# A change to a kernel

A Trainium2 kernel in raw Bass. Each change is traced through the code before it is run; then its result is given, and at the end why.

## The inputs

From the reference program:

~~~python
D_MODEL = 1024
BATCH = 1
SEQ = 256
DEPTH = 1
DEC_BATCH = 8
DEC_SEQ = 1
PAST_LEN = 2048
PAGE_SIZE = 128
HEAD_DIM = 64
ATT_HEADS = 8
ATT_W = ATT_HEADS * HEAD_DIM
MEM_HEADS = 4
MEM_W = MEM_HEADS * HEAD_DIM
CONV_W = D_MODEL // 4
MIX_W = ATT_W + CONV_W + MEM_W
PROJ_W = 3 * ATT_W + MEM_W + 3 * CONV_W
N_MEM = 256
CONV_K = 3
MOBA_BLOCK = 256
MOBA_TOPK = 3
Q_BLOCK = 128
N_EXPERTS = 32
TOP_K = 4
D_FF = D_MODEL
SWIGLU_LIMIT = 7.0
SWIGLU_ALPHA = 1.702
EXPERT_BLOCK = 128
LN_EPS = 1e-5
DN_ALPHA = (2 * DEPTH) ** 0.25
DN_BETA = (8 * DEPTH) ** -0.25
kernel_name = 'moba_shortconv_memxattn_moe_step'
~~~

The reference program's inputs, by name, type and shape:

~~~text
x_prompt: float32 [1, 256, 1024]
x_sample: float32 [8, 1, 1024]
cache_k: float32 [1, 160, 128, 8, 64]
cache_v: float32 [1, 160, 128, 8, 64]
cache_mem_k: float32 [1, 8, 256, 4, 64]
cache_mem_v: float32 [1, 8, 256, 4, 64]
state_conv: float32 [1, 8, 2, 256]
page_table: int32 [8, 16]
mem_prompt: float32 [1, 256, 1024]
w_in: float32 [1, 1024, 2560]
w_mem_kv: float32 [1, 1024, 512]
w_conv: float32 [1, 3, 256]
g_mix: float32 [1, 1024]
w_out: float32 [1, 1024, 1024]
ln1_g: float32 [1, 1024]
ln1_b: float32 [1, 1024]
w_router: float32 [1, 1024, 32]
b_router: float32 [1, 32]
w_gate_up: float32 [1, 32, 1024, 2048]
b_gate_up: float32 [1, 32, 2048]
w_down: float32 [1, 32, 1024, 1024]
b_down: float32 [1, 32, 1024]
ln2_g: float32 [1, 1024]
ln2_b: float32 [1, 1024]
~~~

## The kernel

This version passes the check below. Parts that the changes do not touch are left out, as marked.

~~~python
from contextlib import ExitStack
import concourse.bass as bass
from concourse import mybir
ALU = mybir.AluOpType
ACT = mybir.ActivationFunctionType
AX = mybir.AxisListType
F32 = mybir.dt.float32
BF16 = mybir.dt.bfloat16
I32 = mybir.dt.int32
U32 = mybir.dt.uint32
BIG = 1.0e30
PARTS = 128
# ... lines 13 to 19 left out
def layer_kernel(nc, x_prompt, x_sample, cache_k, cache_v, cache_mem_k, cache_mem_v, state_conv, page_table,
# ... lines 21 to 50 left out
    HALF = D // 2
# ... lines 52 to 65 left out
    with ctx:
# ... lines 67 to 90 left out
        bank = [ctx.enter_context(nc.psum_tensor(f"bank{i}", [PARTS, 512], F32))[:, :] for i in range(8)]
# ... lines 92 to 190 left out
        ident = const(PARTS)
# ... lines 192 to 285 left out
        pt_copied, pv_ready, o_copied = sem("unit_turned_copied"), sem("unit_pv"), sem("unit_out_copied")
# ... lines 287 to 292 left out
        l_ready, sm_max, sm_exp = sem("score_rows"), sem("softmax_max"), sem("softmax_exp")
# ... lines 294 to 334 left out
        NU = len(units)
# ... lines 336 to 363 left out
        def _(sp):
# ... lines 365 to 380 left out
            sp.dma_start(ln1_gain, ln1_g[0][None, :].broadcast_to([PARTS, D])).then_inc(ln1_in, 16)
            sp.dma_start(ln1_bias, ln1_b[0][None, :].broadcast_to([PARTS, D])).then_inc(ln1_in, 16)
# ... lines 383 to 385 left out
            sp.wait_ge(pv_ready, NU)
# ... lines 387 to 400 left out
            sp.dma_start(ln2_gain, ln2_g[0][None, :].broadcast_to([PARTS, D])).then_inc(ln2_in, 16)
            sp.dma_start(ln2_bias, ln2_b[0][None, :].broadcast_to([PARTS, D])).then_inc(ln2_in, 16)
# ... lines 403 to 441 left out
            sp.wait_ge(gu_used, last_no * KC + 4)
            sp.dma_start(bias_down, b_down[0]).then_inc(down_bias_in, 16)
            for c in range(2):
                sp.wait_ge(y_ready, c + 1)
                sp.dma_start(y_prompt[0, c * PARTS:(c + 1) * PARTS, :], x_rows[:, c, :]).then_inc(out_done, 16)
            sp.wait_ge(y_ready, 3)
            sp.dma_start(y_sample[:, 0, :], x_rows[0:NS, 2, :]).then_inc(out_done, 16)
            sp.wait_ge(out_done, 16 * 4)
            sp.wait_ge(rows_stored, 16 * 6)
            sp.wait_ge(conv_stored, 16 * 2)
        @block.tensor
        def _(pe):
            def tile_wait(i):
                if i >= 4:
                    pe.wait_ge(tile_copied, i - 3)
            def copied(t):
                pe.wait_ge(tile_copied, tile_no[t] + 1)
            def spread(b):
                if b == 1:
                    pe.wait_ge(page_rows_ready, 1)
                if b >= 2:
                    pe.wait_ge(front_scored, b - 1)
                    pe.wait_ge(query_kept, b - 1)
                pe.matmul(bank[6 + b % 2][:, :], row_pick(b), q_new, start=True, stop=True).then_inc(qb_ready, 1)
            def row_pick(b):
                return ident[0:NS, b:b + 1].broadcast_to([NS, PARTS])
            pe.wait_ge(consts_made, IDENT_MADE)
            pe.wait_ge(consts_made, PAGE_HOT_MADE)
            pe.wait_ge(page_f_ready, 1)
            pe.matmul(bank[7][:, 0:NS], page_hot, page_nos, start=True, stop=True).then_inc(page_spread, 1)
            for i, (kind, n) in enumerate(tiles):
                out = bank[i % 4]
                tile_wait(i)
                if kind == "small":
                    if n == 0:
                        pe.wait_ge(smalls_in, 48)
                        last = pe.transpose(out[:, 0:KC], stage[0:KC, 0:PARTS], ident[0:KC, 0:KC])
                    elif n == 1:
                        for j in range(2):
                            last = pe.transpose(out[:, j * 3:j * 3 + 3], stage[0:3, 256 + j * 128:384 + j * 128], ident[0:3, 0:3])
                    else:
                        for j in range(2):
                            last = pe.transpose(out[:, j * 16:j * 16 + 16], stage[0:16, 512 + j * 128:640 + j * 128],
                                                ident[0:16, 0:16])
                elif kind == "xt":
                    pe.wait_ge(x_in, 32)
                    for c in range(3):
                        rows = PARTS if c < 2 else NS
                        last = pe.transpose(out[:, c * PARTS:c * PARTS + rows],
                                            x_rows[0:rows, c, n * PARTS:(n + 1) * PARTS], ident[0:rows, 0:rows])
                elif kind == "proj":
                    pe.wait_ge(w_q_in if n < CK else w_k_in if n < CV else w_v_in if n < CM else w_m_in if n < CC else w_ch_in, 16)
                    copied(("xt", KC - 1))
                    for k in range(KC):
                        w = w_in_a[:, k, n * PARTS:(n + 1) * PARTS] if n < 16 else \
                            w_in_b[:, k, (n - 16) * PARTS:(n - 15) * PARTS]
                        last = pe.matmul(out[:, 0:T], w, x_cols[:, k, :], start=(k == 0), stop=(k == KC - 1))
                elif kind == "mt":
                    pe.wait_ge(mem_in, 16)
                    for c in range(2):
                        last = pe.transpose(out[:, c * PARTS:(c + 1) * PARTS],
                                            mem_rows[:, c, n * PARTS:(n + 1) * PARTS], ident[:, :])
                elif kind == "mkv":
                    pe.wait_ge(w_mem_in, 16)
                    copied(("mt", KC - 1))
                    for k in range(KC):
                        last = pe.matmul(out[:, 0:NMEM], w_mem[:, k, n * PARTS:(n + 1) * PARTS], mem_x[:, k, :],
                                         start=(k == 0), stop=(k == KC - 1))
                elif kind in ("qs", "ks", "vs", "qms"):
                    first, chunks = {"qs": (CQ, 4), "ks": (CK, 4), "vs": (CV, 4), "qms": (CM, 2)}[kind]
                    copied(("proj", first + chunks - 1))
                    for j in range(chunks):
                        last = pe.transpose(out[0:NS, j * PARTS:(j + 1) * PARTS], p_cols[:, first + j, NP:T], ident[:, :])
                else:
                    copied(("mkv", 3))
                    for j in range(4):
                        src = mem_cols[:, j, n * PARTS:(n + 1) * PARTS] if kind == "mr" else \
                            p_cols[:, (CK if kind == "kr" else CV) + j, n * PARTS:(n + 1) * PARTS]
                        last = pe.transpose(out[:, j * PARTS:(j + 1) * PARTS], src, ident[:, :])
                last.then_inc(tile_ready, 1)
# ... lines 522 to 527 stand in the diff
                if i >= 2:
                    pe.wait_ge(exp_done, 2 * (i - 1))
                k = mem_cols[p:p + HD, h // 2, :] if mem else p_cols[p:p + HD, CK + h // 2, 0:NP]
                for c, (a, z) in enumerate(spans(mem)):
                    out = bank[i % 2][:, a:z]
                    q = p_cols[p:p + HD, (CM if mem else CQ) + h // 2, c * PARTS:(c + 1) * PARTS]
                    last = pe.matmul(out, q, k[:, 0:z - a], start=True, stop=mem)
                    if not mem:
                        if i == MHEADS:
                            pe.wait_ge(consts_made, EYES_MADE)
                        last = pe.matmul(out, head_slope_eye[:, h, :], dist[:, PARTS * (1 - c):NP], start=False, stop=True)
                last.then_inc(sc_ready, 1)
            def turn_probs(n):
                mem = units[n][0]
                pe.wait_ge(norm_done, n + 1)
                if n >= 1:
                    pe.wait_ge(pt_copied, n)
                blocks = [(0, 0), (0, 1), (1, 0), (1, 1)] if mem else [(0, 0), (0, 1), (1, 1)]
                for to, (g, c) in enumerate(blocks):
                    at_col = spans(mem)[c][0] + g * PARTS
                    last = pe.transpose(bank[2][:, to * PARTS:(to + 1) * PARTS], probs[:, n % 2, at_col:at_col + PARTS], ident[:, :])
                last.then_inc(pt_ready, 1)
            def unit_values(n):
                mem, h = units[n]
                p = HD * (h % 2)
                pe.wait_ge(pt_copied, n + 1)
                if n >= 2:
                    pe.wait_ge(o_copied, n - 1)
                out = bank[4][p:p + HD, (n % 2) * NP:(n % 2 + 1) * NP]
                for g in range(2):
                    v = mkv_rows[:, g, MW + h * HD:MW + (h + 1) * HD] if mem else v_rows[:, g, h * HD:(h + 1) * HD]
                    first = 0 if mem or g == 0 else PARTS
                    last = pe.matmul(out[:, first:NP], v, probs_t[:, n % 2, g * NP:(g + 1) * NP - first], start=(g == 0), stop=(g == 1))
                last.then_inc(pv_ready, 1)
            def turn_scores():
                pe.wait_ge(own_kept, 1)
                pe.wait_ge(front_scored, NS)
                pe.wait_ge(back_scored, NS)
                for g in range(PAGES):
                    last = pe.transpose(LOGIT_BANK[g // 4][0:ROWS, (g % 4) * PARTS:(g % 4 + 1) * PARTS], scores[:, g, :], ident[:, :])
                    if g % 4 == 3:
                        last.then_inc(l_ready, 1)
            pe.wait_ge(tile_copied, len(tiles))
            unit_scores(0)
# ... lines 572 to 582 stand in the diff
                    unit_values(i - 2)
            pe.wait_ge(o_copied, NU)
            pe.wait_ge(conv_done, 1)
            for j in range(2):
                last = pe.transpose(bank[4][0:CONV_ROWS, j * PARTS:(j + 1) * PARTS], p_cols[:, CC + j, NP - 2:T], ident[:, :])
            last.then_inc(conv_turned, 1)
            def memory_queries(i):
                if i >= 2:
                    pe.wait_ge(mem_scored, i - 1)
                for b in (2 * i, 2 * i + 1):
                    last = pe.matmul(MEM_BANK[i][:, (b % 2) * MW:(b % 2 + 1) * MW], row_pick(b), qm_new,
# ... lines 594 to 599 stand in the diff
                                    logits[:, g * PARTS:(g + 1) * PARTS], ident[0:ROWS, 0:ROWS])
            last.then_inc(ptt_ready, 1)
            pe.matmul(bank[5][0:NS, 320:320 + ROWS], po_spread, ident[0:ROWS, 0:ROWS], start=True, stop=True)\
                .then_inc(po_ready, 1)
            memory_queries(1)
            def out_proj(c, banks, halves=(0, 1)):
                rows = PARTS if c < 2 else NS
                for half in halves:
                    for j in range(KC):
                        last = pe.matmul(banks[half][0:rows, :], o_cols[:, j, c * PARTS:c * PARTS + rows],
                                         w_o[:, j, half * HALF:(half + 1) * HALF], start=(j == 0), stop=(j == KC - 1))
                if halves[-1] == 1:
                    last.then_inc(proj_ready, 1)
            def turn_x1(c):
                rows = PARTS if c < 2 else NS
                pe.wait_ge(x1_ready, c + 1)
                if c:
                    pe.wait_ge(x1t_copied, 2 * c)
                for k in range(KC):
                    last = pe.transpose(bank[2 + k // 4][:, (k % 4) * PARTS:(k % 4) * PARTS + rows],
                                        x_rows[0:rows, c, :].rearrange("t (p k) -> t k p", k=KC)[:, k, :], ident[0:rows, 0:rows])
                    if k % 4 == 3:
                        last.then_inc(x1t_ready, 1)
            def prompt_logits():
                pe.wait_ge(x1t_copied, 4)
                pe.wait_ge(router_in, 32)
                for k in range(KC):
                    grp = k % 4
                    last = pe.matmul(bank[0][32 * grp:32 * grp + E, 0:NP], w_r[:, k, :], o_cols[:, k, 0:NP],
                                     start=(k < 4), stop=(k >= 4))
                last.then_inc(lgt_ready, 1)
                pe.wait_ge(lgt_copied, 1)
                pe.wait_ge(inverse_ready, 2)
                for c in range(2):
                    last = pe.matmul(bank[4][:, c * E:(c + 1) * E], logit_parts[:, c * PARTS:(c + 1) * PARTS], sum_logits,
                                     start=True, stop=True)
                last.then_inc(lg_ready, 1)
            def square_sums():
                pe.wait_ge(sq_ready, 1)
                sections = ((OATT, 4, bank[4][:, 0:NP]), (OCONV, 2, bank[4][:, NP:2 * NP]), (OMEM, 2, bank[5][:, 0:NP]))
                for first, n, out in sections:
                    for j in range(n):
                        last = pe.matmul(out, ones, squares[:, first + j, :], start=(j == 0), stop=(j == n - 1))
                last.then_inc(ss_ready, 1)
            def turn_memory_scores():
                pe.wait_ge(mem_scored, NS // 2)
                pe.wait_ge(rt_ready, 1)
                for g in range(2):
                    last = pe.transpose(bank[4][0:MROWS, g * PARTS:(g + 1) * PARTS], mem_scores[:, g, :], ident[:, :])
                last.then_inc(mm_ready, 1)
            def turn_memory_probs():
                pe.wait_ge(mm_norm, 1)
                for g in range(2):
                    last = pe.transpose(bank[4][:, 256 + g * MROWS:256 + (g + 1) * MROWS],
                                        mem_probs[:, g * PARTS:(g + 1) * PARTS], ident[0:MROWS, 0:MROWS])
                last.then_inc(mmt_ready, 1)
            def memory_values():
                pe.wait_ge(mmt_copied, 1)
                pe.wait_ge(w_mem_in, 32)
                for b in range(NS):
                    grp, q = b % 4, b // 4
                    for g in range(2):
                        last = pe.matmul(bank[1][32 * grp:32 * grp + 32, q * MW:(q + 1) * MW], mem_pt[:, g, :],
                                         mem_v[:, b, g, :], start=(g == 0), stop=(g == 1))
                last.then_inc(mpv_done, 1)
            def memory_columns():
                pe.wait_ge(mom_ready, 1)
                for q in range(2):
                    for j in range(2):
                        last = pe.matmul(bank[5][:, 256 + j * NS + 4 * q:256 + j * NS + 4 * q + 4],
                                         mem_masked[:, q, j * PARTS:(j + 1) * PARTS], grp_sel, start=True, stop=True)
            pe.wait_ge(ptt_copied, 2)
            for b in range(NS):
                out = bank[6 + b % 2]
                cols = slice(32 * (b // 4), 32 * (b // 4) + 32)
                if b >= 2:
                    pe.wait_ge(om_ready, masked_count(b - 2))
                for g in range(PAGES):
                    if g % (PAGES // 2) == 0:
                        if g:
                            last.then_inc(unit_read, 1)
                        pe.wait_ge(ring_in[b % 2][g // (PAGES // 2)], ring_total(b))
                    grp = g % 4
                    last = pe.matmul(out[32 * grp:32 * grp + 32, :], scores[:, g, cols],
                                     ring[b % 2][:, g * AW:(g + 1) * AW], start=(g < 4), stop=False)
                last.then_inc(unit_read, 1)
                if b == 0:
                    pe.wait_ge(po_copied, 1)
                for grp in range(4):
                    part = slice(grp * PARTS, (grp + 1) * PARTS)
                    last = pe.matmul(out[32 * grp:32 * grp + 32, part], po_new[:, cols], v_new[:, part], start=False, stop=True)
                last.then_inc(pv_done, 1)
                if b == 0:
                    square_sums()
                    memory_queries(2)
                elif b == 1:
                    memory_queries(3)
                    pe.wait_ge(mix_ready, 1)
                    pe.wait_ge(w_out_in, 16)
                    out_proj(0, bank[2:4], [0])
                elif b == 2:
                    turn_memory_scores()
                    out_proj(0, bank[2:4], [1])
                elif b == 3:
                    turn_memory_probs()
                    out_proj(1, bank[0:2], [0])
                elif b == 4:
                    memory_values()
                elif b == 5:
                    memory_columns()
                    columns_of(pe, 0)
                    out_proj(1, bank[0:2], [1])
            turn_x1(0)
            columns_of(pe, 1)
            pe.wait_ge(sq_ready, 2)
            sections = ((OATT, 4), (OATT, 4), (OCONV, 2), (OMEM, 2))
            for grp, (first, n) in enumerate(sections):
                for j in range(n):
                    last = pe.matmul(bank[5][32 * grp:32 * grp + 32, 256:257], sq_s[:, first + j, :], ones[:, 0:1],
                                     start=(j == 0), stop=(j == n - 1))
            last.then_inc(ss_ready, 1)
            pe.wait_ge(mix_ready, 2)
            pe.wait_ge(res_ready, 2)
            for half in range(2):
                for j in (0, 2, 4, 6, 1, 3, 5, 7):
                    grp = j // 2
                    last = pe.matmul(bank[half][32 * grp:32 * grp + 32, :], o_cols[:, j, T - 32:T],
                                     w_o[:, j, half * HALF:(half + 1) * HALF], start=(j % 2 == 0), stop=(j % 2 == 1))
                last.then_inc(parts_ready, 1)
            for half in range(2):
                pe.wait_ge(parts_copied, half + 1)
                last = pe.matmul(bank[6 + half][0:NS, :], sum_groups, sample_parts[:, half, :], start=True, stop=True)
            last.then_inc(proj_ready, 1)
            turn_x1(1)
            prompt_logits()
            turn_x1(2)
            pe.wait_ge(x1t_copied, 6)
            pe.wait_ge(prompt_logits_read, 1)
            for k in range(KC):
# ... lines 739 to 744 stand in the diff
            pe.matmul(ranks[:, 0:E], tri_b, c0, start=True, stop=True)
            pe.matmul(ranks[:, E:2 * E], ones_b, c0, start=True, stop=False)
            pe.matmul(ranks[:, E:2 * E], tri_b, c1, start=False, stop=True)
            pe.matmul(ranks[0:NS, 2 * E:3 * E], ones_b[:, 0:NS], c0, start=True, stop=False)
            pe.matmul(ranks[0:NS, 2 * E:3 * E], ones_b[:, 0:NS], c1, start=False, stop=False)
            pe.matmul(ranks[0:NS, 2 * E:3 * E], tri_b[0:NS, 0:NS], c2, start=False, stop=True)
# ... lines 751 to 762 stand in the diff
                    rows = PARTS if c < 2 else NS
                    for half in range(2):
                        last = pe.matmul(p_gather[half * PAIR:(half + 1) * PAIR, :], slot_hot[0:rows, c, :],
                                         x_rows[0:rows, c, half * HALF:(half + 1) * HALF], start=(c == 0), stop=(c == 2))
                last.then_inc(gat_ready, 1)
            def gather(n):
                pe.wait_ge(hot_ready, n + 1)
                pe.wait_ge(rows_split, 1)
                for c in range(2):
                    for piece in range(3):
                        for half in range(2):
                            pe.matmul(p_gather[half * PAIR:(half + 1) * PAIR, :], slot_hot_b[:, c, :],
                                      x_pieces[c][piece][:, half * HALF:(half + 1) * HALF],
                                      start=(c == 0 and piece == 0), stop=False)
                for half in range(2):
                    last = pe.matmul(p_gather[half * PAIR:(half + 1) * PAIR, :], slot_hot_b[0:PACKED, 2, :],
                                     sample_packed[:, half * HALF:(half + 1) * HALF], start=False, stop=True)
                last.then_inc(gat_ready, 1)
            def turn_gathered(n):
                pe.wait_ge(gat_copied, n + 1)
                for j in range(4):
                    last = pe.transpose(p_gather[:, j * PARTS:(j + 1) * PARTS], xg[:, j * PARTS:(j + 1) * PARTS], ident[:, :])
                last.then_inc(xgt_ready, 1)
            def gate_up_bias(i, side):
                pe.wait_ge(bias_hot_ready, i + 1)
                for g in range(GROUPS):
                    last = pe.matmul(p_gu[side][g * SLOTS:(g + 1) * SLOTS, :], bias_hot[side].broadcast_to([3 * E, SLOTS]),
                                     bias_up.rearrange("p (s n) -> p s n", s=2)[:, :, g * QUARTER:(g + 1) * QUARTER],
                                     start=True, stop=False)
                last.then_inc(hot_used, 1)
            def gate_up_tile(e, side, k):
                pe.wait_ge(gu_in[k], e * 16 + 16)
                for g in range(GROUPS):
                    last = pe.matmul(p_gu[side][g * SLOTS:(g + 1) * SLOTS, :],
                                     xg_t[:, k % 4, k // 4, side * SLOTS:(side + 1) * SLOTS],
                                     gate_up_w[:, k, :].rearrange("p (s n) -> p s n", s=2)[:, :, g * QUARTER:(g + 1) * QUARTER],
                                     start=False, stop=(k == KC - 1))
                last.then_inc(gu_used, 1)
            def spread_tokens():
                pe.wait_ge(tokens_ready, 1)
                pe.wait_ge(sums_zeroed, 1)
                for a, per_token in enumerate((slot4, w4)):
                    for k in range(TOPK):
                        n = TOPK * a + k
                        if n >= 2:
                            pe.wait_ge(spread_kept, n - 1)
                        for c in range(3):
                            rows = PARTS if c < 2 else NS
                            last = pe.matmul(bank[6 + n % 2][:, c * PARTS:c * PARTS + rows],
                                             per_token[0:rows, c, k:k + 1].broadcast_to([rows, PARTS]),
                                             ident[0:rows, 0:rows], start=True, stop=True)
                        last.then_inc(tokens_spread, 1)
            def turn_hidden(n):
                pe.wait_ge(hd_ready, n + 1)
                for r in range(2):
                    last = pe.transpose(p_hid_t[:, r * PARTS:(r + 1) * PARTS],
                                        hid.rearrange("p (c r) -> p r c", r=2)[:, r, :], ident[:, :])
                last.then_inc(hdt_ready, 1)
            def turn_expert_weights():
                pe.wait_ge(tokens_ready, 1)
                pe.wait_ge(sums_zeroed, 1)
                for c in range(3):
                    rows = PARTS if c < 2 else NS
                    last = pe.matmul(bank[5][PAIR:PAIR + E, c * PARTS:c * PARTS + rows], expert_weight[0:rows, c, :],
                                     ident[0:rows, 0:rows], start=True, stop=True)
                last.then_inc(tokens_spread, 1)
            def down(n, e):
                pe.wait_ge(hdt_copied, n + 1)
                pe.wait_ge(dn_copied, 2 * n + 2)
                for k in range(DK):
                    pe.wait_ge(dn_in[k], e * 16 + 16)
                    for h in range(2):
                        for r in range(2):
                            at_row = h * PAIR + r * SLOTS
                            last = pe.matmul(p_down[at_row:at_row + SLOTS, :], hid_t[:, r, k, :],
                                             down_rows[:, k, r, h * HALF:(h + 1) * HALF],
                                             start=(k == 0), stop=(k == DK - 1))
                    last.then_inc(dn_used, 1)
            def add_quad(quad, d):
                pe.wait_ge(weight_ready, quad + 1)
# ... lines 843 to 892 left out
            def turn_sums(c, h):
                rows = PARTS if c < 2 else NS
                for t in range(4):
                    pe.matmul(final[c][h][0:rows, t * PARTS:(t + 1) * PARTS],
                              expert_sum[:, 4 * h + t, c * PARTS:c * PARTS + rows], ident[:, :], start=(t == 0), stop=False)
# ... lines 898 to 928 left out
        def _(act):
# ... lines 930 to 973 left out
            for i in range(NU + 2):
                if 1 <= i <= NU:
# ... lines 976 to 980 left out
                if i < NU:
# ... lines 982 to 987 left out
                if 1 <= i <= NU:
# ... lines 989 to 995 left out
                    act.activation(probs_t[:, n % 2, 0:wide], bank[2][:, 0:wide], ACT.Copy).then_inc(pt_copied, 1)
# ... lines 997 to 1012 left out
            act.wait_ge(sm_max, 1)
# ... lines 1014 to 1146 left out
        def _(pool):
# ... lines 1148 to 1151 left out
            step(pool.memset(ident, 0.0))
            pool.affine_select(ident, ident, [[-1, PARTS]], ALU.not_equal, 1.0, base=0, channel_multiplier=1)\
# ... lines 1154 to 1204 left out
            def multiply_back(b, q):
# ... lines 1206 to 1208 left out
                pool.tensor_tensor(pages, pages, q_wide[b % 4].unsqueeze(1).broadcast_to([PARTS, 4, AW]), ALU.mult)\
# ... lines 1210 to 1217 left out
            for h in range(HEADS):
                last = pool.tensor_scalar(head_slope_eye[:, h, :], ident, -2.0 ** (-8.0 * (h + 1) / HEADS), None, ALU.mult)
# ... lines 1220 to 1270 left out
            def load_router():
                pool.wait_ge(mem_scored, 2)
                pool.dma_start(w_r, w_router[0].rearrange("(p k) e -> p k e", p=PARTS)).then_inc(router_in, 16)
                pool.dma_start(br_row, b_router[0][None, :].broadcast_to([PARTS, E])).then_inc(router_in, 16)
# ... lines 1275 to 1305 left out
        def _(dve):
# ... lines 1307 to 1340 left out
            def multiply(b, q):
# ... lines 1342 to 1345 left out
                step(dve.tensor_tensor(pages, pages, bank[6 + b % 2][:, :].unsqueeze(1).broadcast_to([PARTS, 4, AW]), ALU.mult))
# ... lines 1347 to 1353 left out
            def unit_visit(i):
                if 1 <= i <= NU:
# ... lines 1356 to 1360 left out
                if i < NU:
# ... lines 1362 to 1369 left out
            def own_scores():
# ... lines 1371 to 1374 left out
                dve.tensor_tensor(so_spread.rearrange("p (b h) -> p b h", b=NS), delta8.rearrange("p (b h) -> p b h", b=NS),
                                  so.unsqueeze(1).broadcast_to([NS, NS, HEADS]), ALU.mult).then_inc(so_ready, 1)
# ... lines 1377 to 1448 left out
            def layernorm_center(c, banks, order):
# ... lines 1450 to 1452 left out
                for half in range(2):
                    cols = slice(half * HALF, (half + 1) * HALF)
                    step(dve.scalar_tensor_tensor(x[:, cols], x[:, cols], ALPHA, banks[half][0:rows, :], ALU.mult, ALU.add,
# ... lines 1456 to 1469 left out
            step(dve.tensor_tensor(lb, lb, pen.unsqueeze(1).unsqueeze(3).broadcast_to([ROWS, PAGES, NBLK, BLK // PAGES]),
# ... lines 1471 to 1473 left out
            dve.tensor_scalar(stat[:, 2:3], stat[:, 1:2], -1.0, None, ALU.mult).then_inc(sm_max, 1)
            def score_memory(i):
# ... lines 1476 to 1478 left out
                q = MEM_BANK[i][:, :].rearrange("p (b n) -> p b n", b=2).unsqueeze(2).broadcast_to([PARTS, 2, 2, MW])
# ... lines 1480 to 1484 left out
            dve.wait_ge(o_copied, NU)
# ... lines 1486 to 1505 left out
            hot_head = hot8.unsqueeze(2).broadcast_to([PARTS, HEADS, HD])
# ... lines 1507 to 1520 left out
            def mask_memory():
                dve.wait_ge(mpv_done, 1)
                dve.tensor_tensor(mem_masked.rearrange("p q (h d) -> p (q h) d", h=MHEADS),
                                  bank[1][:, :].rearrange("p (q d) -> p q d", d=HD),
                                  hot4.rearrange("p q h -> p (q h)").unsqueeze(2).broadcast_to([PARTS, 2 * MHEADS, HD]),
# ... lines 1526 to 1554 left out
            dve.tensor_tensor(o_cols[:, :, NP:T], o_cols[:, :, NP:T], g_cols.unsqueeze(2).broadcast_to([PARTS, KC, NS]),
# ... lines 1556 to 1567 left out
            step(dve.tensor_tensor(lg[:, 0:2, :], pl[:, 0:2, :], br_row.unsqueeze(1).broadcast_to([PARTS, 2, E]), ALU.add))
# ... lines 1569 to 1576 left out
            dve.tensor_tensor(w4, max8[:, :, 0:TOPK], max8[:, :, 0:1].broadcast_to([PARTS, 3, TOPK]), ALU.subtract)\
               .then_inc(xm_ready, 1)
            step(dve.tensor_tensor(onehot, iota32.unsqueeze(1).unsqueeze(1).broadcast_to([PARTS, 3, TOPK, E]),
                                   topf[:, :, 0:TOPK].unsqueeze(3).broadcast_to([PARTS, 3, TOPK, E]), ALU.is_equal))
# ... lines 1581 to 1584 left out
            step(dve.tensor_tensor(nb_cmp, cnt.unsqueeze(2).broadcast_to([PARTS, E, STEPS]),
                                   thresholds.unsqueeze(1).broadcast_to([PARTS, E, STEPS]), ALU.is_gt))
# ... lines 1587 to 1591 left out
            st = starts.unsqueeze(1).broadcast_to([PARTS, 2, E])
# ... lines 1593 to 1596 left out
            step(dve.tensor_tensor(oh_g, onehot, slots_g.unsqueeze(2).broadcast_to([PARTS, 3, TOPK, E]), ALU.mult))
# ... lines 1598 to 1600 left out
            def slots(n):
# ... lines 1602 to 1604 left out
                dve.tensor_tensor(slot_eq, slot_id.unsqueeze(1).unsqueeze(3).broadcast_to([PARTS, 3, PAIR, TOPK]),
                                  slot4.unsqueeze(2).broadcast_to([PARTS, 3, PAIR, TOPK]), ALU.is_equal).then_inc(step_a, 1)
# ... lines 1607 to 1674 left out
            step(dve.tensor_tensor(ends_cmp, block_iota.unsqueeze(2).broadcast_to([1, bi, E]),
                                   ends[0:1].unsqueeze(1).broadcast_to([1, bi, E]), ALU.is_ge))
# ... lines 1677 to 1688 left out
            step(dve.tensor_tensor(w4, w4, w4s.unsqueeze(2).broadcast_to([PARTS, 3, TOPK]), ALU.mult))
            step(dve.tensor_tensor(weight_hot, onehot, w4.unsqueeze(3).broadcast_to([PARTS, 3, TOPK, E]), ALU.mult))
# ... lines 1691 to 1728 left out
            def center(c):
# ... lines 1730 to 1732 left out
                for half in range(2):
                    cols = slice(half * HALF, (half + 1) * HALF)
                    step(dve.scalar_tensor_tensor(x[:, cols], x[:, cols], ALPHA, final[c][half][0:rows, :], ALU.mult,
# ... lines 1736 to 1776 left out
~~~

## The check

Each version is built for the chip and then run in the instruction-level simulator with its race detector on. The run must end, and the outputs must be finite and agree with the reference within bounds. A version can fail by a data race, a semaphore race, a deadlock, NaN or inf, wrong values, a read of memory that it has not written, or a refusal by the build. The simulator fills memory that was never written with NaN and refuses most reads of bytes that still belong to an earlier tile.

## Change 1, to the kernel above

~~~diff
--- before.py
+++ after.py
@@ -522,6 +522,10 @@
                 for b in SPREAD_AFTER.get((kind, n), ()):
                     copied(("qs", 0))
                     spread(b)
+            def hold_clock(n, out, cols=512):
+                for _ in range(n):
+                    pe.matmul(out[:, 0:cols], ident, ident.unsqueeze(1).broadcast_to([PARTS, cols // PARTS, PARTS]),
+                              start=True, stop=True)
             def unit_scores(i):
                 mem, h = units[i]
                 p = HD * (h % 2)
@@ -572,11 +576,15 @@
             for i in range(NU + 2):
                 if i + 1 < NU:
                     unit_scores(i + 1)
+                if i == 0:
+                    hold_clock(14, bank[5])
                 if i == 2:
                     pe.wait_ge(so_ready, 1)
                     pe.matmul(bank[3][0:ROWS, 0:1], so_spread, ones[0:NS, 0:1], start=True, stop=True).then_inc(own_ready, 1)
                 if i == 9:
                     turn_scores()
+                if i >= NU - 1:
+                    hold_clock(4 * (i - NU + 2) if i <= NU else 0, bank[2][:, 3 * PARTS:4 * PARTS], PARTS)
                 if 1 <= i <= NU:
                     turn_probs(i - 1)
                 if 2 <= i:
@@ -594,6 +602,8 @@
                                      start=True, stop=True)
                 last.then_inc(qb_ready, 1)
             memory_queries(0)
+            pe.wait_ge(sm_max, 1)
+            hold_clock(3, bank[7])
             pe.wait_ge(sm_p, 1)
             for g in range(PAGES):
                 last = pe.transpose(bank[2 + g // 8][:, (g % 8) * ROWS:(g % 8 + 1) * ROWS],
@@ -739,6 +749,7 @@
                 last = pe.matmul(bank[4][0:NS, 2 * E:3 * E], o_cols[:, k, NP:T], w_r[:, k, :],
                                  start=(k == 0), stop=(k == KC - 1))
             last.then_inc(lg_ready, 1)
+            hold_clock(2, bank[5])
             pe.wait_ge(ch_ready, 1)
             c0, c1, c2 = chosen[:, 0, :], chosen[:, 1, :], chosen[0:NS, 2, :]
             ranks, counts = bank[6], bank[6][:, 3 * E:4 * E]
@@ -751,12 +762,14 @@
             pe.matmul(counts, ones_b, c0, start=True, stop=False)
             pe.matmul(counts, ones_b, c1, start=False, stop=False)
             pe.matmul(counts, ones_b[0:NS, :], c2, start=False, stop=True).then_inc(cnt_ready, 1)
+            hold_clock(1, bank[5])
             pe.wait_ge(rp_ready, 1)
             for a, row in enumerate((starts, ends)):
                 for r in range(3):
                     last = pe.matmul(bank[7][r * E:(r + 1) * E, a:a + 1], row, ident[:, 0:1], start=True, stop=True)
             last.then_inc(rg_ready, 1)
             p_gu, p_down, p_gather, p_hid_t = (bank[0], bank[4]), bank[1], bank[2], bank[3]
+            hold_clock(3, bank[5])
             def gather_first():
                 pe.wait_ge(hot_ready, 1)
                 for c in range(3):
~~~

### Trace

1. The diff, hunk by hunk.
 - Hunk 1 defines `hold_clock(n, out, cols=512)`: n matmuls of `ident` by broadcast `ident`, `start=True, stop=True`, with no semaphore.
 - Hunk 2a issues 14 of them into `bank[5]` at i == 0.
 - Hunk 2b issues 4*(i-NU+2) of them into `bank[2][:, 384:512]` for i >= NU-1, before `turn_probs(i - 1)`.
 - Hunk 3 adds `pe.wait_ge(sm_max, 1)` and three into `bank[7]`.
 - Hunk 4 issues two into `bank[5]` after the sample router logits.
 - Hunk 5 issues one into `bank[5]` after `cnt_ready`.
 - Hunk 6 issues three into `bank[5]` after `rg_ready`.

2. Is the new instruction legal? `ident` is `const(PARTS)`, used as a [128, 128] operand. With cols=512 the moving operand is [128, 4, 128], 512 elements, and the output is 512 fp32, one 2 KiB bank, the limit the Trainium skill gives in "PSUM — Partial Sum Buffer". With cols=128 it is [128, 1, 128] into 128 columns. A 3-D moving operand with a 2-D output already appears in `gate_up_bias`. `out[:, 0:cols]` on the 128-column slice stays inside it. Who writes `ident`? Pool does, and PE starts with `pe.wait_ge(consts_made, IDENT_MADE)`, so all later uses are covered.

3. Hunk 2a. Who could be reading bank 5 at i == 0? The tile phase uses `bank[i % 4]`, banks 0 to 3; `spread` uses 6 and 7; unit scores use 0 and 1. The printed writes of bank 5 belong to later products (`po_spread`, `square_sums` and `memory_columns` among them). If `LOGIT_BANK` includes bank 5, its transposes come at i == 9 on the same PE queue, and matmuls complete in program order. `start=True` on those later groups overwrites. No conflict is visible.

4. Hunk 2b, trip counts. The suffixes seen are `i == MHEADS` for the first attention unit, with MEM_HEADS = 4 and ATT_HEADS = 8, so NU = 12. The loop runs i = 0..13. At i = 11 the count is 4*(11-12+2) = 4; at i = 12 it is 8; at i = 13 the condition gives 0. The last trip adds nothing.

5. Hunk 2b, ordering at i = 11. The preceding trip i = 10 issues `unit_scores(11)`, then `turn_probs(9)`, then `unit_values(8)`.
 - `turn_probs(9)` waits `norm_done` >= 10 and `pt_copied` >= 9 and writes bank 2 columns 0:384, then increments `pt_ready` to 10.
 - `unit_values(8)` waits `pt_copied` >= 9, which covers the copies of units 0 to 8 only, and `o_copied` >= 7.
 - At i = 11, `i + 1 < NU` is 12 < 12, false, so no scores are issued and no wait is met. `hold_clock(4, bank[2][:, 384:512], 128)` comes next.
 - ACT is meanwhile given `act.activation(probs_t[:, n % 2, 0:wide], bank[2][:, 0:wide], ACT.Copy).then_inc(pt_copied, 1)` for n = 9, released by the transposes of unit 9. It raises `pt_copied` to 10.
 The first PE wait for `pt_copied` >= 10 is in `turn_probs(10)`: `if n >= 1: pe.wait_ge(pt_copied, n)`, and that stands after the new matmuls. Nothing on PE orders them after the copy of unit 9.

6. Is the order implied by some other wait? `o_copied` >= 7 concerns unit 6. `norm_done` >= 10 was taken before unit 9 was turned, so it cannot report that copy. Neither closes the gap. The same pattern holds at i = 12: `unit_values(9)` waited `pt_copied` >= 10, while the eight new matmuls precede `turn_probs(11)` with its wait for 11, and ACT may be copying unit 10.

7. Do the bytes overlap? Unit 9 is an attention unit: `blocks` has three entries, so the transposes fill columns 0:384, and the new output is 384:512. `wide` is assigned in left-out lines; three blocks make 384 the natural value. The bytes therefore probably do not overlap and the values would survive. Nor does clearing `has_written` hurt, since transposes are complete and nothing accumulates there.

8. Does disjointness of columns suffice? The Trainium skill, "PSUM — Partial Sum Buffer", says that a TensorE write and a ScalarE read in one bank × 32-partition quadrant at the same time raise `PSUM_COLLISION`, even at disjoint columns, and corrupt the reader's data. Both accesses here span all 128 partitions of bank 2, so all four quadrants are shared. The suspicion stands.

9. Does the passing code depend on such overlap elsewhere? In `unit_values`, unit n may write bank 4 while unit n-1 is copied, but p = 64*(h % 2) alternates with n (memory heads 0..3 then attention heads 0..7), so the quadrants differ. `prompt_logits_read` is waited before writing `bank[4][0:NS, 2 * E:3 * E]`, although the prompt logits occupy 0:2E. That wait is needed only for the bank. The base thus keeps engines apart by bank and quadrant, and the new lines break that discipline.

10. Hunk 3. `sm_max` is incremented by DVE after `stat[:, 1:2]` is negated, after the `lb` work; the new wait is on work preceding `sm_p`, which is waited next anyway, so it adds no cycle visible here. Is bank 7 idle? `front_scored` >= NS and `back_scored` >= NS in `turn_scores` cover the DVE and Pool scoring of query spreads. Whether a logit or `MEM_BANK[0]` sits in bank 7 is in left-out lines; that stays undecided. The next printed PE write of bank 7 is unit b = 1, with `start=(g < 4)`.

11. Hunks 4 to 6. The sample sum of squares in bank 5 column 256 is followed by `pe.wait_ge(parts_copied, half + 1)`, whose increment should follow consumption of it. The counts and ranks are in bank 6, the region picks in bank 7, the gather in bank 2. `turn_expert_weights` writes bank 5 later on the same queue with `start=True`. No live data in bank 5 is printed between those points.

12. Weighing. All extra matmuls terminate and none changes a semaphore, so a deadlock or semaphore race has no support. Values look intact for the bytes concerned. The first fault met is the unordered PE write into bank 2 at i = 11 against ACT's copy of unit 9 from the same bank and quadrants, repeated at i = 12. The remaining doubt is whether the checker treats disjoint columns of one bank as a conflict. The forecast is a data race of the PSUM bank kind.

Verdict before the run: it fails with a data race (chance of passing: 23 in 100).

### Result

The version failed with a data race.

~~~text
PsumBankConflict: PSUM bank conflict (core 0): Activation READ(bank2) and the earlier PE WRITE(bank2) both use PSUM bank 2, partitions 0-31, and nothing orders them: the earlier instruction is PE instruction #411 and engine Activation is only synchronized with PE instructions through #405.
Prior Instruction I-922 :  PE Matmult out=[dt.float32@bank2_set+384:[[512, 128], [1, 128]]] in=[dt.float32@consts_set:[[1330, 128], [1, 128]], dt.float32@consts_set:[[1330, 128], [1, 128]]] start_tensor_calc=True stop_tensor_calc=True tile_size=(128, 128) tile_position=(0, 0) 
Current Instruction I-2375 : ACT Activation wait:S[unit_pv]>=8 out=[dt.float32@work_set+512:[[4128, 128], [1, 384]]] in=[dt.float32@bank2_set:[[512, 128], [1, 384]], 0, 1, 0] func=ActivationFunctionType.Copy  update:S[unit_turned_copied]++1
~~~

## Trying a fix

Step 5 found it: PE #411 is the last of four `hold_clock` matmuls at i = 11, the Activation read is unit 9's copy, and #405 is the last transpose of `turn_probs(9)`. PE needs `pt_copied` >= i - 1 before the new matmuls, at i = 12 too.

~~~diff
--- before.py
+++ after.py
@@ -585,4 +585,5 @@
                     turn_scores()
                 if i >= NU - 1:
+                    pe.wait_ge(pt_copied, i - 1)
                     hold_clock(4 * (i - NU + 2) if i <= NU else 0, bank[2][:, 3 * PARTS:4 * PARTS], PARTS)
                 if 1 <= i <= NU:
~~~

At i = 11, 12 and 13 the waits are for 10, 11 and 12 copies, whose transposes are already issued, so no cycle arises. The next copy waits for `turn_probs(i - 1)`, which follows the new matmuls, so both sides are ordered. The remaining risk is a hidden conflict in banks 5 or 7, where some readers stand in left-out lines; the printed waits likely cover them. Chance of passing: 88 in 100.

The patched version passed the check.

The pass confirms that the wait orders both bursts in the simulator; the patched version was not run on a chip. The patch cures the fault and keeps every filler matmul, giving up only the overlap of a burst with the preceding copy. At i = 13 the wait guards no matmul and repeats the one in `unit_values(11)`. Placing the filler after the wait inside `turn_probs` would also do. The forecast's word on banks 5 and 7 was a guess at left-out lines, and no run tested those hunks alone.

## Why change 1 failed

The rule that decides the case is in the message and in the Trainium skill's page "PSUM — Partial Sum Buffer": accesses of two engines are kept apart by bank and quadrant, not by address. Before the change, the next PE write to bank 2 was a transpose in `turn_probs`, behind `pe.wait_ge(pt_copied, n)`.

On a chip, overlap in time raises `PSUM_COLLISION` and can corrupt the reader's data (not run).

The trace in hindsight. The forecast was right. Steps 5, 6 and 8 decided it, and they hold: no wait before the burst covers the preceding copy, and disjoint columns do not excuse that. Recounted, trips 11, 12 and 13 give 4, 8 and 0 matmuls, as step 4 says. The message settles step 7's guess about `wide` (384 for this unit) and step 12's doubt whether disjoint columns count. Step 10's question about bank 7 rested on left-out lines; the patched version keeps that hunk and passes, which answers it for the simulator only. The site at i = 12 is not named by the message but lacks the same order, and the patched version's wait covers it.

To carry over. When filler matmuls are added into spare columns of a PSUM bank, check that every access of another engine to that bank in the same quadrants is ordered before the filler or after it. Where such a read comes first, as here, a wait that covers its end must stand before the filler; disjoint columns do not replace it, while another bank or other quadrants would.
